# A change to a kernel

A Trainium2 kernel in raw Bass. Each change is traced through the code before it is run; then its result is given, and at the end why.

## The inputs

From the reference program:

~~~python
D_MODEL = 1024
BATCH = 1
SEQ = 2048
DEPTH = 1
DEC_BATCH = 8
DEC_SEQ = 4
PAST_LEN = 4096
PAGE_SIZE = 128
R_HEADS = 8
R_HEAD_DIM = 64
R_WIDTH = R_HEADS * R_HEAD_DIM
DECAY_RANK = 64
ICLR_RANK = 64
SHIFT_WIDTH = 3 * R_WIDTH + DECAY_RANK + ICLR_RANK
GN_EPS = 64e-5
A_HEADS = 8
A_KV_HEADS = 2
A_HEAD_DIM = 64
A_WIDTH = A_HEADS * A_HEAD_DIM
A_GROUP = A_HEADS // A_KV_HEADS
KV_WIDTH = A_KV_HEADS * A_HEAD_DIM
IDX_HEADS = 8
IDX_DIM = 32
TOPK_MAX = 256
Q_BLOCK = 128
PLE_DIM = 256
RMS_EPS = 1e-6
SPLITS = (SHIFT_WIDTH, R_WIDTH, A_WIDTH, KV_WIDTH, KV_WIDTH, IDX_HEADS * IDX_DIM, IDX_DIM, IDX_HEADS, A_WIDTH, D_MODEL, D_MODEL)
N_IN_COLS = SHIFT_WIDTH + R_WIDTH + 2 * A_WIDTH + 2 * KV_WIDTH + IDX_HEADS * IDX_DIM + IDX_DIM + IDX_HEADS + 2 * D_MODEL
kernel_name = "rwkv7_dsa_gated_hybrid_step"
_drawn_inputs = setup_inputs
def setup_inputs(seed: int = 0) -> dict:
    key = jax.random.key(seed)
    ks = jax.random.split(key, 32)
    f32 = jnp.float32
    nrm = lambda i, shape, scale: jax.random.normal(ks[i], shape, f32) * scale
    n_pages = PAST_LEN // PAGE_SIZE
    n_used = DEC_BATCH * n_pages
    n_phys = (n_used * 5) // 4
    perm = jax.random.permutation(ks[0], n_phys)
    page_table = perm[:n_used].reshape(DEC_BATCH, n_pages).astype(jnp.int32)
    return {
        'x_prompt': nrm(1, (BATCH, SEQ, D_MODEL), 1.0),
        'x_sample': nrm(2, (DEC_BATCH, DEC_SEQ, D_MODEL), 1.0),
        'p_prompt': nrm(3, (DEPTH, BATCH, SEQ, PLE_DIM), 1.0),
        'p_sample': nrm(4, (DEPTH, DEC_BATCH, DEC_SEQ, PLE_DIM), 1.0),
        'state_rwkv': nrm(5, (DEPTH, DEC_BATCH, R_HEADS, R_HEAD_DIM, R_HEAD_DIM), 0.5),
        'state_shift': nrm(6, (DEPTH, DEC_BATCH, SHIFT_WIDTH), 1.0),
        'cache_kv': nrm(7, (DEPTH, n_phys, PAGE_SIZE, 2, A_KV_HEADS, A_HEAD_DIM), 1.0),
        'cache_idx_k': nrm(8, (DEPTH, n_phys, PAGE_SIZE, IDX_DIM), 1.0),
        'page_table': page_table,
        'g_pre': 1.0 + nrm(9, (DEPTH, D_MODEL), 0.1),
        'w_in': nrm(10, (DEPTH, D_MODEL, N_IN_COLS), D_MODEL ** -0.5),
        'mu_shift': jax.random.uniform(ks[11], (DEPTH, SHIFT_WIDTH), f32),
        'w0': nrm(12, (DEPTH, R_WIDTH), 0.5),
        'w2': nrm(13, (DEPTH, DECAY_RANK, R_WIDTH), DECAY_RANK ** -0.5),
        'a0': nrm(14, (DEPTH, R_WIDTH), 0.1),
        'a2': nrm(15, (DEPTH, ICLR_RANK, R_WIDTH), ICLR_RANK ** -0.5),
        'k_k': 1.0 + nrm(16, (DEPTH, R_WIDTH), 0.1),
        'k_a': 1.0 + nrm(17, (DEPTH, R_WIDTH), 0.1),
        'r_k': nrm(18, (DEPTH, R_HEADS, R_HEAD_DIM), 0.1),
        'lnx_g': 1.0 + nrm(19, (DEPTH, R_WIDTH), 0.1),
        'lnx_b': nrm(20, (DEPTH, R_WIDTH), 0.01),
        'w_out_rwkv': nrm(21, (DEPTH, R_WIDTH, D_MODEL), R_WIDTH ** -0.5),
        'w_out_dsa': nrm(22, (DEPTH, A_WIDTH, D_MODEL), A_WIDTH ** -0.5),
        'w_out': nrm(23, (DEPTH, D_MODEL, D_MODEL), D_MODEL ** -0.5),
        'g_post': 1.0 + nrm(24, (DEPTH, D_MODEL), 0.1),
        'w_ple': nrm(25, (DEPTH, PLE_DIM, D_MODEL), PLE_DIM ** -0.5),
        'w_ple_gate': nrm(26, (DEPTH, D_MODEL, D_MODEL), D_MODEL ** -0.5),
    }
def setup_inputs(seed=0):
    import zlib
    import numpy as np
    out = dict(_drawn_inputs(seed))
    spreads = {}
    factors = {'k_k': 2.72, 'lnx_b': 8.0}
    for name, (base, spread) in spreads.items():
        noise = np.random.default_rng([zlib.crc32(name.encode()), seed]).standard_normal(out[name].shape)
        drawn = base * np.exp(spread * noise) if base else spread * noise
        out[name] = __import__('jax').numpy.asarray(drawn.astype(out[name].dtype))
    for name, factor in factors.items():
        out[name] = (out[name] * factor).astype(out[name].dtype)
    return out
~~~

## The kernel

This version passes the check below. Parts that the changes do not touch are left out, as marked.

~~~python
import concourse.bass as bass
import concourse.mybir as mybir
import numpy as np
from contextlib import ExitStack
F32 = mybir.dt.float32
BF16 = mybir.dt.bfloat16
I32 = mybir.dt.int32
U8 = mybir.dt.uint8
ALU = mybir.AluOpType
ACT = mybir.ActivationFunctionType
AX = mybir.AxisListType
D, T, PL = 1024, 2048, 256
SB, ST, PAST, PAGE = 8, 4, 4096, 128
NS = SB * ST
RH, HD, RW, SHIFT = 8, 64, 512, 1664
# ... lines 16 to 19 left out
P = 128
# ... lines 21 to 43 left out
LQ = L_S // 4
QUARTERS = [(slice(NS * j, NS * j + NS), slice(LQ * j, LQ * j + LQ)) for j in range(4)]
LOW = -3.0e38
class Chain:
# ... lines 48 to 53 left out
    def mark(self, ins):
        self.n += 1
        ins.then_inc(self.sem, 1)
# ... lines 57 to 63 left out
class Stage:
# ... lines 65 to 74 left out
    def sb(self, name, shape, dt=F32):
        return self.ctx.enter_context(self.nc.sbuf_tensor(f"{self.name}_{name}", shape, dt))
    def ps(self, name, shape=(P, 512), dt=F32):
        return self.ctx.enter_context(self.nc.psum_tensor(f"{self.name}_{name}", list(shape), dt))
# ... lines 79 to 110 left out
def stage_front(nc, t, k, h_t, z_t, z_s, w_idx, w_idx_s, scores, part):
    NPG = PAST // PAGE
    NPH = t["cache_idx_k"].shape[1]
    with Stage(nc, "fro") as s:
# ... lines 115 to 147 left out
        ident_ok, const_ok, zeroed, made = s.sem("ident_ok"), s.sem("const_ok"), s.sem("zeroed"), s.sem("made")
# ... lines 149 to 405 left out
        def _(act):
            def normalise(n):
# ... lines 408 to 416 left out
                if n >= 0:
# ... lines 418 to 421 left out
                    act.activation(xn[n % 2][0:m, :], x[0:m, n, :], ACT.Copy, scale=rstd[0:m, n:n + 1]).then_inc(scaled, 1)
            def evict(e, j, g):
# ... lines 424 to 431 left out
                act.activation(out[e % 3][0:width, 0:m], acc[e % 2][0:width, 0:m], ACT.Copy).then_inc(evicted, 1)
# ... lines 433 to 491 left out
        def _(dve):
# ... lines 493 to 503 left out
            for n in range(NT + 1):
# ... lines 505 to 508 left out
                for j in range(2):
                    dve.tensor_tensor(h_t[:, 4 * j:4 * j + 4, n * P:n * P + m],
                                      wk[2 * (n % 2) + j][:, 0:4 * m].rearrange("p (k c) -> p k c", c=m),
                                      g_pre[:, 4 * j:4 * j + 4, None].to_broadcast([P, 4, m]), ALU.mult).then_inc(put, 1)
# ... lines 513 to 541 left out
            for piece, bank in enumerate((wk[5], wk[0], wk[1])):
                c, n = 512 * piece, min(512, LQ - 512 * piece)
                dve.wait_ge(s_summed, piece + 1)
                dve.tensor_copy(part[:, c:c + n], bank[:, 0:n]).then_inc(part_ok, 1)
# ... lines 546 to 552 left out
            for b, sl, width in index_units():
                c = score_slice(b) + 512 * sl
                o = scores[:, c:c + width]
                for h in range(IH):
                    wh = w_idx[:, IH * b + h:IH * b + h + 1]
                    dve.wait_ge(relued, m + 1)
                    if h:
                        dve.wait_ge(summed, m)
                        ins = dve.scalar_tensor_tensor(o, rel[m % 8][:, 0:width], wh, o, ALU.mult, ALU.add)
                    elif sl == b // 4:
                        j = b % 4
                        ins = dve.scalar_tensor_tensor(o, rel[m % 8][:, 0:width], wh, k.causal[:, 384 - P * j:384 - P * j + width],
# ... lines 565 to 646 left out
class RwkvFeatures:
# ... lines 648 to 718 left out
    def squash(self, act, it):
        act.wait_ge(self.f_xs, it + 1)
        act.activation(self.tza[0:64, :], self.xs[0:64, 12, :], ACT.Tanh).then_inc(self.f_tanh, 1)
        act.activation(self.tza[64:P, :], self.xs[64:P, 12, :], ACT.Copy).then_inc(self.f_tanh, 1)
# ... lines 723 to 752 left out
class GroupNorm:
# ... lines 754 to 773 left out
    def half_tanh(self, act, it, zg):
        act.activation(self.gth[:, :, :], zg, ACT.Tanh, scale=0.5).then_inc(self.g_th, 1)
        act.wait_ge(self.g_th, it + 1)
        act.activation(self.gth[:, :, :], self.gth[:, :, :], ACT.Copy, scale=0.5).then_inc(self.g_half, 1)
# ... lines 778 to 812 left out
def stage_rwkv(nc, t, k, z_t, y_t, weights):
    C, H = 64, 32
    NC = P // C
    BLK = 2 * NC * 2
    GR = NC * 2
    with Stage(nc, "rwk") as s:
        E = [P, 4, P]
        w2a2 = s.sb("w2a2", [P, RW])
# ... lines 821 to 826 stand in the diff
        zg = [s.sb(f"zg{i}", E) for i in range(2)]
        xs = [s.sb(f"xs{i}", [P, 13, P]) for i in range(2)]
        tza = s.sb("tza", [64, P])
        kr, sq, th_w, th_a, mix, cum, kk, bs = (s.sb(n, E) for n in ("kr", "sq", "th_w", "th_a", "mix", "cum", "kk", "bs"))
# ... lines 831 to 834 left out
        kb, kbz = (s.sb(n, [P, 2, 4, P]) for n in ("kb", "kbz"))
        kbt = s.sb("kbt", [P, 2, NC, 4, C])
        vx = [s.sb(f"vx{i}", [P, NC, 4, C]) for i in range(2)]
        ar = [s.sb(f"ar{i}", [P, 4, NC, 2, C]) for i in range(3)]
        v_tok = [s.sb(f"v_tok{i}", [P, GR, P]) for i in range(3)]
        k_tok = [s.sb(f"k_tok{i}", [P, GR, P]) for i in range(2)]
        b_tok = [s.sb(f"b_tok{i}", [P, GR, P]) for i in range(2)]
        gram = [s.sb(f"gram{i}", [P, BLK, 2, 2, C]) for i in range(2)]
# ... lines 843 to 848 stand in the diff
        kept = s.sb("kept", [P, 2, 2, HD])
        y_tok = [s.sb(f"y_tok{i}", [P, NC, 2, 2, HD]) for i in range(2)]
        y_sum, y_var = s.sb("y_sum", [P, 8]), s.sb("y_var", [P, 8])
        y_c, y_sq = s.sb("y_c", [P, 8, HD]), s.sb("y_sq", [P, 8, HD])
# ... lines 853 to 857 left out
        xx, zz, qy, oo = (s.ps(n, [P, 2, 512]) for n in ("xx", "zz", "qy", "oo"))
        set_up, loaded, g_in, zeroed, step = (s.sem(n) for n in ("set_up", "loaded", "g_in", "zeroed", "step"))
        z_in, zg_in = s.sems("z_in", 2), s.sems("zg_in", 2)
        x1_ok, pm_ok, mixed, tanhed, kr_ok, squared, k_summed, clamped = (
            s.sem(n) for n in ("x1_ok", "pm_ok", "mixed", "tanhed", "kr_ok", "squared", "k_summed", "clamped"))
# ... lines 863 to 866 left out
        kbt_ok, rk_ok, b_summed, bs_ok, bonus_ok, bias_ok = (
            s.sem(n) for n in ("kbt_ok", "rk_ok", "b_summed", "bs_ok", "bonus_ok", "bias_ok"))
        v_turned, k_turned, b_turned, v_ok, k_ok, b_ok = (
            s.sem(n) for n in ("v_turned", "k_turned", "b_turned", "v_ok", "k_ok", "b_ok"))
        grammed, masked, p_ok, sq_ok, t_ok, acc1_ok, acc_ok = (
            s.sem(n) for n in ("grammed", "masked", "p_ok", "sq_ok", "t_ok", "acc1_ok", "acc_ok"))
        flipped, side_ok, side_c, corner_ok, inv_ok = (
            s.sem(n) for n in ("flipped", "side_ok", "side_c", "corner_ok", "inv_ok"))
        q_ok, q_copied, u_ok, u_copied, r_half, o_ok, st, keep, y_ok, y_copied = (
            s.sem(n) for n in ("q_ok", "q_copied", "u_ok", "u_copied", "r_half", "o_ok", "st", "keep", "y_ok", "y_copied"))
# ... lines 877 to 894 left out
        def half_of(e):
            return slice(HD * e, HD * e + HD)
        def fourth(x, h):
            return slice(C * x + H * h, C * x + H * h + H)
        def sub(h):
            return slice(H * h, H * h + H)
        def tokens(c):
            return slice(C * c, C * c + C)
        def block_no(e, c, p2):
            return 2 * NC * e + 2 * c + p2
        def lower(g):
            return g[:, :, 1, 0, :]
        FOURTHS = [(x, h) for h in range(2) for x in range(2)]
        HEADS = [(p2, x, e) for p2 in range(2) for x in range(2) for e in range(2)]
        ALONG = [(p2, e, x) for p2 in range(2) for e in range(2) for x in range(2)]
        ROUNDS = range(-3, NT + 1)
        def there(m):
            return 0 <= m < NT
        @block.sync
        def _(sp):
# ... lines 915 to 918 left out
            def free_z(m, i):
                if m:
                    sp.wait_ge(x1_ok, 2 * m - 1 + i)
                    sp.wait_ge(pm_ok, 2 * m - 1 + i)
            def load_gate(e, w):
                sp.dma_start(zg[e % 2][:, w, :], g_rows[:, w, e * P + 1:e * P + 1 + P]).then_inc(zg_in[e % 2], 16)
            for m in range(4):
# ... lines 926 to 929 left out
                if m == 0:
                    for p in range(4):
                        sp.dma_start(g_tok[half_of(p % 2), p // 2, :],
                                     t["lnx_g"][:, P * p:P * p + P].to_broadcast([C, P])).then_inc(g_in, 16)
            for n in range(NT):
# ... lines 935 to 938 left out
                sp.wait_ge(u_ok, NC * n + 1)
# ... lines 940 to 946 left out
                if n + 4 < NT:
# ... lines 948 to 951 left out
                    sp.wait_ge(u_ok, NC * n + 2)
# ... lines 953 to 965 left out
            for e in range(2):
                sp.dma_start(t["rwkv_prompt"].rearrange("l b (p two) v k -> two v (l b p) k", two=2)[e],
                             s_out[:, :, half_of(e)]).then_inc(wrote, 16)
            sp.wait_ge(wrote, 48)
            sp.wait_ge(weights.in_sbuf, 16 * weights.PIECES)
        @block.gpsimd
# ... lines 972 to 979 stand in the diff
                pool.wait_ge(z_in[i], 48 * m + 48)
                if m:
                    pool.wait_ge(mixed, 3 * m - 2 + 2 * i)
                pool.tensor_tensor(pm[:, w, :], zi[:, w, 0:P],
                                   k.param[:, r + w.start:r + w.stop, None].to_broadcast([P, w.stop - w.start, P]), ALU.mult).then_inc(pm_ok, 1)
            def end_keys(m):
# ... lines 986 to 988 left out
                    pool.wait_ge(k_turned, m)
                    pool.wait_ge(b_turned, m)
                for i in range(2):
# ... lines 992 to 1009 stand in the diff
                pool.tensor_tensor(kept[:, :, :, :], state[c % 2][:, :, :, :],
                                   p_end[n % 3][:, :, c].rearrange("p (h b) -> p b h", b=2)[:, :, :, None].to_broadcast([P, 2, 2, HD]),
                                   ALU.mult).then_inc(keep, 1)
# ... lines 1013 to 1018 left out
            def add_bonus(m):
# ... lines 1020 to 1025 left out
                pool.tensor_tensor(b[:, :, :], b[:, :, :], h_b[:, :, None].to_broadcast(E), ALU.add).then_inc(bias_ok, 1)
            def scale_y(e):
                pool.wait_ge(yn_ok, e + 1)
                pool.wait_ge(y_varied, e + 1)
                pool.tensor_tensor(y_g[:, :, :].rearrange("p (c b e) v -> p c (b e v)", c=NC, b=2), y_n[:, :, :].rearrange("p (c b e) v -> p c (b e v)", c=NC, b=2),
                                   g_tok[:, :, :].rearrange("p b f -> p (b f)")[:, None, :].to_broadcast([P, NC, 2 * P]), ALU.mult).then_inc(yg_ok, 1)
# ... lines 1032 to 1038 left out
            for n in ROUNDS:
                if there(n):
                    keep_state(n, 0)
                if there(n + 1):
                    end_keys(n + 1)
                if there(n + 3):
                    shifted(n + 3, 0)
                if there(n + 1):
                    first_product(n + 1)
                if there(n):
# ... lines 1049 to 1060 left out
        def _(pe):
# ... lines 1062 to 1079 left out
            def norms(m):
                pe.wait_ge(rnb_ok, m + 1)
                for p in range(4):
                    last = pe.transpose(zz[:, 1, P * p:P * p + P], rnb[:, 2 * p:2 * p + 2, :].rearrange("p e v -> p (e v)"), k.ident[:, :])
# ... lines 1084 to 1089 left out
            def turn_keys(m):
                pe.wait_ge(kbt_ok, 2 * m + 1)
# ... lines 1092 to 1097 left out
            def turn_rates(m):
                pe.wait_ge(kbt_ok, 2 * m + 2)
# ... lines 1100 to 1117 left out
            def grams(m, c):
                if c == 0:
                    pe.wait_ge(kbz_ok, m + 1)
                    pe.wait_ge(a_ok, m + 1)
                    pe.wait_ge(r_ok, m + 1)
# ... lines 1123 to 1142 stand in the diff
                for b in range(BLK):
                    for x, h in FOURTHS:
                        w = fourth(x, h)
                        by = pw[r % 2][w, b, sub(h)] if r == 0 else pw[r % 2][w, b, 0:H]
                        if r == 0:
                            src, at = low[w, b, sub(h)], slice(64 * b, 64 * b + H)
                        elif r < 4:
                            src, at = ta[r % 2][w, b, :, :].rearrange("p i c -> p (i c)"), slice(64 * b, 64 * b + 64)
                        else:
                            src, at = ta[r % 2][w, b, 1, :], slice(64 * b + H, 64 * b + 64)
                        last = pe.matmul(zz[w, 0, at], by, src, start=True, stop=True)
                last.then_inc(sq_ok, 1)
            def side(m):
                pe.wait_ge(flipped, m + 1)
                for b in range(BLK):
                    for x in range(2):
                        w = fourth(x, 0)
                        last = pe.matmul(zz[fourth(x, 1), 0, 64 * b:64 * b + H], lower(gram[m % 2])[w, b, sub(1)], pw[1][w, b, :],
                                         start=True, stop=True)
                last.then_inc(side_ok, 1)
            def corner(m):
                pe.wait_ge(side_c, m + 1)
# ... lines 1165 to 1172 stand in the diff
                    pe.wait_ge(v_ok, n + 1)
                    pe.wait_ge(masked, 4 * n + 4)
                for p2, e, x in ALONG:
                    last = pe.matmul(qy[half_of(x), e, 64 * p2:64 * p2 + 64], gram[n % 2][half_of(x), block_no(e, c, p2), 0, 0, :],
                                     v_tok[n % 3][half_of(x), 2 * c + p2, half_of(e)], start=(p2 == 0), stop=False, skip_group_check=True)
                return last
            def open_chunk(n, c):
# ... lines 1180 to 1187 left out
                for p2, x, e in HEADS:
                    last = pe.matmul(qy[half_of(x), e, 64 * p2:64 * p2 + 64], ar[n % 3][half_of(e), 2 * p2 + x, c, 0, :], now[half_of(e), x, p2, :],
# ... lines 1190 to 1193 left out
                for p2, x, e in HEADS:
                    pe.matmul(oo[half_of(e), x, 64 * p2:64 * p2 + 64], k_tok[n % 2][half_of(x), 2 * c + p2, half_of(e)],
                              v_tok[n % 3][half_of(x), 2 * c + p2, half_of(e)], start=(p2 == 0), stop=False, skip_group_check=True)
            def solve(n, c):
                m = NC * n + c
                pe.wait_ge(q_copied, m + 1)
                if c == 0:
                    pe.wait_ge(inv_ok, 2 * n + 2)
                for p2, e, x in ALONG:
                    last = pe.matmul(qy[half_of(x), e, P + 64 * p2:P + 64 * p2 + 64], inv[n % 2][half_of(x), block_no(e, c, p2), :],
                                     q_tok[m % 2][half_of(x), e, p2, :], start=False, stop=True, skip_group_check=True)
                last.then_inc(u_ok, 1)
            def take_in(n, c):
# ... lines 1207 to 1209 left out
                for p2, x, e in HEADS:
                    last = pe.matmul(oo[half_of(e), x, 64 * p2:64 * p2 + 64], b_tok[n % 2][half_of(x), 2 * c + p2, half_of(e)],
# ... lines 1212 to 1290 left out
        def _(act):
# ... lines 1292 to 1306 left out
            def raw_keys(m):
# ... lines 1308 to 1311 left out
                for j in range(4):
                    last = act.activation(kr[:, j, :], xs[m % 2][:, 4 + j, :], ACT.Copy, scale=par("k_k", j))
# ... lines 1314 to 1335 left out
                last.then_inc(mix_ok, 1)
            def exps(m):
                act.wait_ge(scanned, m + 1)
                if m:
# ... lines 1340 to 1346 stand in the diff
                    act.wait_ge(keep, NC * (m - 2))
                    act.wait_ge(kbt_ok, 2 * (m - 2))
                act.activation(p_end[m % 3][:, :, :], cum[:, :, C - 1::C], ACT.Exp, scale=decay_half()).then_inc(e_ok, 1)
            def root(m):
                act.wait_ge(clamped, m + 1)
                act.activation(nrm[:, :], nrm[:, :], ACT.Sqrt).then_inc(rooted, 1)
            def spread_norms(m):
# ... lines 1354 to 1356 left out
                act.activation(rnb[:, :, :], nrm[:, :, None].to_broadcast([P, 8, HD]), ACT.Copy).then_inc(rnb_ok, 1)
            def take_values(m):
# ... lines 1359 to 1361 left out
                act.activation(v_tok[m % 3][:, :, :], xx[:, 0, :].rearrange("p (c f) -> p c f", c=GR), ACT.Copy).then_inc(v_ok, 1)
            def take_keys(m):
# ... lines 1364 to 1366 left out
                act.activation(k_tok[m % 2][:, :, :], xx[:, 1, :].rearrange("p (c f) -> p c f", c=GR), ACT.Copy).then_inc(k_ok, 1)
            def take_rates(m):
                act.wait_ge(b_turned, m + 1)
                act.activation(b_tok[m % 2][:, :, :], xx[:, 1, :].rearrange("p (c f) -> p c f", c=GR), ACT.Copy, scale=-0.5).then_inc(b_ok, 1)
            def take_square(m, r):
                act.wait_ge(sq_ok, 5 * m + r + 1)
                act.activation(ta[(r + 1) % 2][:, :, 0, :], zz[:, 0, :].rearrange("p (b i c) -> p b i c", i=2, c=H)[:, :, 0, :], ACT.Copy)\
                   .then_inc(t_ok, 1)
            def take_side(m):
                act.wait_ge(side_ok, m + 1)
# ... lines 1377 to 1386 stand in the diff
                    act.wait_ge(bonus_ok, m)
                act.activation(flat(bs[:, :, :]), xx[:, 0, :], ACT.Copy, scale=0.5).then_inc(bs_ok, 1)
            def take_q(n, c):
                m = NC * n + c
                act.wait_ge(q_ok, m + 1)
                act.activation(q_tok[m % 2][:, :, :, :].rearrange("p e b v -> p e (b v)"), qy[:, :, 0:P], ACT.Copy).then_inc(q_copied, 1)
            def take_y(n, c):
# ... lines 1394 to 1397 left out
                act.activation(y_tok[n % 2][:, c, :, :, :].rearrange("p b e v -> p e b v"),
                               qy[:, :, 2 * P:3 * P].rearrange("p e (b v) -> p e b v", b=2), ACT.Copy).then_inc(y_copied, 1)
# ... lines 1400 to 1413 left out
            for n in ROUNDS:
                loop, inverse, features, inputs, norm = there(n), there(n + 1), there(n + 2), there(n + 3), there(n - 1)
# ... lines 1416 to 1463 left out
            act.activation(s_out[:, :, :], xx[0:HD, 0, :].rearrange("p (a c) -> p a c", a=4), ACT.Copy).then_inc(s_copied, 1)
        @block.vector
        def _(dve):
            chain = Chain(dve, step)
            for i, (name, by) in enumerate((("w0", 0.5), ("a0", 0.5), ("k_a", 0.5), ("k_a", 0.5), ("lnx_g", 0.5), ("lnx_b", 0.5))):
                r = PR[name][0]
                chain.mark(dve.tensor_scalar(half[:, i, :], k.param[:, r:r + 4], by, None, ALU.mult))
            r = PR["mu_shift"][0]
            chain.mark(dve.tensor_scalar(keep_mu[:, :], k.param[:, r:r + 13], -1.0, 1.0, ALU.mult, ALU.add))
            for p in range(4):
# ... lines 1474 to 1479 stand in the diff
                    chain.mark(dve.tensor_scalar(mask4[w, C * i:C * i + C], m[w, w], sign, None, ALU.mult))
            chain.catch_up()
            chain.mark(dve.tensor_tensor(half[:, 3, :], half[:, 3, :], k.one_ka[:, :], ALU.add))
            dve.wait_ge(g_in, 64)
            chain.mark(dve.tensor_scalar(g_tok[:, :, :], g_tok[:, :, :], 0.5, None, ALU.mult))
            chain.catch_up()
            dve.sem_inc(set_up, 1)
            def add_parts(m, i):
                w = X_PARTS[i]
                dve.wait_ge(x1_ok, 2 * m + i + 1)
                dve.wait_ge(pm_ok, 2 * m + i + 1)
# ... lines 1491 to 1504 left out
            def clamp(m):
# ... lines 1506 to 1508 left out
                dve.tensor_scalar(nrm[:, :], zz[:, 1, 0:8], 1e-24, None, ALU.max).then_inc(clamped, 1)
# ... lines 1510 to 1512 left out
            def unit_key(m):
# ... lines 1514 to 1517 left out
                dve.tensor_tensor(flat(kk[:, :, :]), flat(kr[:, :, :]), zz[:, 1, :], ALU.mult).then_inc(kk_ok, 1)
# ... lines 1519 to 1527 left out
                dve.tensor_tensor(kb[:, 0, :, :], xs[m % 2][:, 4:8, :], mix[:, :, :], ALU.mult).then_inc(kx_ok, 1)
            def scaled_keys(m):
                dve.wait_ge(e_ok, 3 * m + 2)
# ... lines 1531 to 1537 stand in the diff
            def scaled_rows(m):
                if m >= 3:
                    dve.wait_ge(y_ok, NC * (m - 2) + 1)
                a = ar[m % 3]
# ... lines 1542 to 1552 stand in the diff
            def first_power(m):
                dve.wait_ge(masked, 4 * m + 4)
# ... lines 1555 to 1583 stand in the diff
                if m >= 2:
                    dve.wait_ge(y_ok, m)
                dve.tensor_copy(u_tok[m % 2][:, :, :, :].rearrange("p e b v -> p e (b v)"), qy[:, :, P:2 * P]).then_inc(u_copied, 1)
            def next_state(n, c):
# ... lines 1588 to 1599 left out
            def centre_y(e):
# ... lines 1601 to 1603 left out
                dve.scalar_tensor_tensor(y_c[:, :, :], y_sum[:, :, None].to_broadcast([P, 8, HD]), -1.0 / HD,
# ... lines 1605 to 1613 left out
            def normal_y(e):
                dve.wait_ge(idev_ok, e + 1)
                dve.tensor_tensor(y_n[:, :, :], y_c[:, :, :], y_var[:, :, None].to_broadcast([P, 8, HD]), ALU.mult).then_inc(yn_ok, 1)
# ... lines 1617 to 1679 left out
class MergeWeights:
# ... lines 1681 to 1686 left out
    def room(self, name, shape):
        return self.ctx.enter_context(self.nc.sbuf_tensor(name, shape, F32, side="right"))
    def rows(self, name):
        return self.t[name][0].rearrange("(c p) d -> p c d", p=P)
    def load_piece(self, eng, i):
# ... lines 1692 to 1698 left out
        else:
            eng.dma_start(self.g_post[:, w], self.t["g_post"][:, w].to_broadcast([P, 2 * P])).then_inc(self.in_sbuf, 16)
def stage_merge(nc, t, k, z_t, z_s, y_t, y_s, weights, rest):
# ... lines 1702 to 1705 left out
    W = 2 * P
    with Stage(nc, "mrg") as s:
# ... lines 1708 to 1712 left out
        part = s.sb("part", [P, W])
# ... lines 1714 to 1720 left out
        after = q[:, :, :, :].rearrange("p q t c -> p (q t c)")
        y_tok = after[0:NS, 0:RW]
        g_y, g_sq, g_mean = (after[:, RW + 4 * NS * i:RW + 4 * NS * i + 4 * NS].rearrange("p (a c) -> p a c", a=4) for i in range(3))
        po, pw, pg = s.ps("po", [P, D]), s.ps("pw", [P, D]), s.ps("pg", [P, D])
# ... lines 1725 to 1728 left out
        o_ok, sq_ok, rms_ok, inv_ok, half, n_ok, x2_ok = (s.sem(n) for n in ("o_ok", "sq_ok", "rms_ok", "inv_ok", "half", "n_ok", "x2_ok"))
        p_ok, p_c, pw_ok, xt_ok, xt_c, g_ok, th_ok, s_ok, out_ok = (
            s.sem(n) for n in ("p_ok", "p_c", "pw_ok", "xt_ok", "xt_c", "g_ok", "th_ok", "s_ok", "out_ok"))
# ... lines 1732 to 1769 left out
        def _(sp):
# ... lines 1771 to 1774 left out
            for i, tile in enumerate(ORDER):
# ... lines 1776 to 1790 left out
                if i:
                    sp.wait_ge(p_ok, i)
# ... lines 1793 to 1825 left out
        def _(pe):
# ... lines 1827 to 1843 left out
            def norm(part, at):
# ... lines 1845 to 1850 left out
                else:
                    pe.wait_ge(gy_ok if part == 1 else gsq_ok, 1)
# ... lines 1853 to 1857 left out
            for i, tile in enumerate(ORDER):
# ... lines 1859 to 1876 left out
                last.then_inc(p_ok, 1)
# ... lines 1878 to 1904 left out
        def _(act):
# ... lines 1906 to 1924 left out
            for i, tile in enumerate(ORDER):
# ... lines 1926 to 1932 left out
                act.activation(sq[0:n, :], po[0:n, :], ACT.Square, scale=0.5, accum_out=ssq[0:n, 0:1]).then_inc(sq_ok, 1)
                act.wait_ge(sq_ok, i + 1)
                act.activation(rstd[0:n, 0:1], ssq[0:n, 0:1], ACT.Sqrt, bias=k.eps[0:n, :], scale=1.0 / D).then_inc(rms_ok, 1)
                act.wait_ge(p_ok, i + 1)
                if i:
                    act.wait_ge(pw_ok, i)
                act.activation(p_t[:, :, 0:n], pw[:, 0:2 * n].rearrange("p (c n) -> p c n", c=2), ACT.Copy).then_inc(p_c, 1)
# ... lines 1940 to 1942 left out
                act.activation(x_t[:, :, 0:n], pg[:, 0:KD * n].rearrange("p (c n) -> p c n", c=KD), ACT.Copy).then_inc(xt_c, 1)
# ... lines 1944 to 1950 left out
        def _(dve):
            def thanks(g):
                return sum(KD * (3 if SAMPLE in tiles else 1) for tiles in GROUPS[0:g])
            def merge(g, d):
# ... lines 1955 to 1968 left out
                dve.tensor_tensor(mrg[g % 2][:, d, 0:m], mrg[g % 2][:, d, 0:m], part[:, 0:m], ALU.add).then_inc(m_ok, 1)
# ... lines 1970 to 1999 left out
            def norm(part, at):
                dve.wait_ge(branched, at + 1)
                dve.wait_ge(m_ok, at)
                got = br[:, at % 2, 0:4 * NS].rearrange("p (a c) -> p a c", a=4)
                if part == 0:
                    dve.tensor_copy(g_y, got).then_inc(gy_ok, 1)
                    dve.wait_ge(gy_ok, 1)
                elif part == 1:
                    dve.tensor_scalar(g_mean, got, -1.0 / HD, None, ALU.mult).then_inc(mean_ok, 1)
                    dve.wait_ge(mean_ok, 1)
                else:
                    dve.tensor_scalar(g_mean, got, 1.0 / HD, GN_EPS, ALU.mult, ALU.add).then_inc(var_ok, 1)
# ... lines 2012 to 2018 left out
            def finish_norm():
# ... lines 2020 to 2025 left out
                dve.tensor_tensor(g_y, g_y, k.param[:, r:r + 4, None].to_broadcast([P, 4, NS]), ALU.mult).then_inc(scaled, 1)
# ... lines 2027 to 2030 left out
            def give(i):
# ... lines 2032 to 2034 left out
                dve.scalar_tensor_tensor(th[0:n, :], th[0:n, :], 1.0, pw[0:n, :], ALU.add, ALU.mult).then_inc(s_ok, 1)
# ... lines 2036 to 2042 left out
            for i, tile in enumerate(ORDER):
# ... lines 2044 to 2048 left out
                dve.reciprocal(rstd[0:n, 1:2], rstd[0:n, 0:1]).then_inc(inv_ok, 1)
                dve.wait_ge(inv_ok, i + 1)
# ... lines 2051 to 2065 left out
class AttendInputs:
    def __init__(self, nc, ctx):
        def sb(name, shape):
            return ctx.enter_context(nc.sbuf_tensor(name, shape, F32))
        self.kt, self.v = sb("att_kt", [P, T]), sb("att_v", [P, NT, P])
        self.qt = [sb(f"att_qt{i}", [P, 4, P]) for i in range(2)]
class SampleReady:
    PAGES = 60
    def __init__(self, nc, ctx):
        def sb(name, shape, dt=F32):
            return ctx.enter_context(nc.sbuf_tensor(name, shape, dt, side="right"))
# ... lines 2077 to 2086 left out
def stage_sample_start(nc, t, k, z_t, z_s, part, ahead, rest, early):
    QK = PAST // 4
    with Stage(nc, "sst") as s:
# ... lines 2090 to 2092 left out
        before, shift = s.sb("before", [SB, SHIFT]), s.sb("shift", [SB, SHIFT])
# ... lines 2094 to 2099 left out
        made, tab_in, masked, mask_out = s.sem("made"), s.sem("tab_in"), s.sem("masked"), s.sem("mask_out")
# ... lines 2101 to 2136 left out
        def _(pool):
# ... lines 2138 to 2140 left out
            pool.wait_ge(masked, 2)
# ... lines 2142 to 2174 left out
        def _(act):
# ... lines 2176 to 2179 left out
            act.activation(shift[:, :], pb[0:SB, 0:SHIFT], ACT.Copy).then_inc(shift_c, 1)
# ... lines 2181 to 2183 left out
            for n in range(0, 6, 2):
                act.wait_ge(turned, n + 1)
                act.activation(tok[:, :, PLACE[n], :], pb[0:NS, 512 * (n % 4):512 * (n % 4) + 512].rearrange("p (h c) -> p h c", h=RH),
                               ACT.Copy).then_inc(copied_a, 1)
        @block.vector
        def _(dve):
# ... lines 2190 to 2204 left out
            dve.tensor_copy(bias[:, :, 0:256].rearrange("p k (x i) -> p k x i", i=32),
                            whole[:, 0:QK].rearrange("p (x k i) -> p k x i", k=4, i=32)).then_inc(masked, 1)
            dve.tensor_copy(bias[:, :, 256:257].rearrange("p k o -> p (k o)"), whole[:, QK:QK + ST]).then_inc(masked, 1)
# ... lines 2208 to 2233 left out
def stage_sample_attend(nc, t, k, z_s, scores, y_s, early):
# ... lines 2235 to 2240 left out
    with Stage(nc, "sat") as s:
# ... lines 2242 to 2252 left out
        inv, share, o, o_2 = s.sb("inv", [NS, SB]), s.sb("share", [NS, SB, 2]), s.sb("o", [NS, HD]), s.sb("o_2", [NS, SB, 2, HD])
# ... lines 2254 to 2258 left out
        turned, scored, s_read, peaked, exped, exp_n, flipped, flip_n, copied, weighed, kept = (
            s.sem(n) for n in ("turned", "scored", "s_read", "peaked", "exped", "exp_n", "flipped", "flip_n", "copied", "weighed", "kept"))
# ... lines 2261 to 2288 left out
        def _(pe):
# ... lines 2290 to 2304 left out
            def turn_weights(b):
# ... lines 2306 to 2308 left out
                for x in range(GP):
                    last = pe.transpose(tp[:, P * x:P * x + P], prob[b % 2][:, x, :, :].rearrange("p k i -> p (k i)"), k.ident[:, :])
                    if x % 4 == 3:
                        last.then_inc(flipped, 1)
# ... lines 2313 to 2356 left out
        def _(act):
            load_pages(act, 2, 2)
            act.activation(th[:, :, :].rearrange("p j (b c) -> p j b c", c=ST), z_s[:, Z_GA:Z_GA + 4, :, 1:5], ACT.Tanh, scale=0.5).then_inc(tanhed, 1)
            for b in range(SB):
# ... lines 2361 to 2369 left out
                act.activation(pt_n[:, :], ps[0:ST, 0, PN], ACT.Copy).then_inc(copied, 1)
                for h in range(2):
                    act.wait_ge(flipped, 2 * b + h + 1)
                    act.activation(pt[:, 4 * h:4 * h + 4, :].rearrange("p x c -> p (x c)"), tp[:, 512 * h:512 * h + 512], ACT.Copy).then_inc(copied, 1)
# ... lines 2374 to 2380 left out
        def _(dve):
# ... lines 2382 to 2392 left out
            def peak_of(b):
# ... lines 2394 to 2398 left out
                dve.tensor_copy(peaks[:, :, :], peak[:, None, :].to_broadcast([1, 4, NS])).then_inc(peak_ok, 1)
# ... lines 2400 to 2418 left out
            def finish(b):
                dve.wait_ge(joined, b + 1)
                total = po[0:NS, JOIN]
                dve.reciprocal(inv[:, b:b + 1], total[:, P:P + 1]).then_inc(j_step, 1)
                dve.wait_ge(j_step, 3 * b + 1)
                dve.tensor_scalar(share[:, b, :], own[:, :], inv[:, b:b + 1], None, ALU.mult).then_inc(j_step, 1)
# ... lines 2425 to 2427 left out
                dve.scalar_tensor_tensor(o_2[:, b, :, :], total[:, None, HD:P].to_broadcast([NS, 2, HD]), share[:, b, 1:2],
                                         o[:, None, :].to_broadcast([NS, 2, HD]), ALU.mult, ALU.add).then_inc(o_ok, 1)
# ... lines 2430 to 2482 left out
def stage_attend(nc, t, k, z_t, z_s, scores, y_t, ahead, early):
    with Stage(nc, "att") as s:
# ... lines 2485 to 2507 left out
        inv_ok, tanhed, gated, y_done, stored = s.sem("inv_ok"), s.sem("tanhed"), s.sem("gated"), s.sem("y_done"), s.sems("stored", 2)
# ... lines 2509 to 2582 left out
        def _(pe):
# ... lines 2584 to 2607 left out
            def flip(i):
                _, n, _ = units[i]
                pe.wait_ge(inv_ok, n // 4 + 1)
# ... lines 2611 to 2630 left out
            flipped = 0
            for first in range(0, len(units), 2):
                group = [i for i in (first, first + 1) if i < len(units)]
                for i in group:
# ... lines 2635 to 2639 left out
                    elif kind == "flip":
                        flip(i)
                        flipped = i
# ... lines 2643 to 2659 left out
        def _(act):
            def exp(n):
                b, hh = pairs[n]
                act.wait_ge(topped, n + 1)
                if hh == 0 and b >= 2:
                    act.wait_ge(inv_ok, b - 1)
# ... lines 2666 to 2754 left out
def build(nc, t):
    z_t = nc.dram_tensor("z_t", [NB, P, T + 1], F32).ap()
    y_t = nc.dram_tensor("y_t", [2, 4, P, T], F32).ap()
    with ExitStack() as ctx:
        k = Constants()
        def const(name, shape, dt=F32):
            return ctx.enter_context(nc.sbuf_tensor(name, shape, dt))
# ... lines 2762 to 2776 left out
        part = brief.enter_context(nc.sbuf_tensor("part", [P, LQ], F32))
# ... lines 2778 to 2810 left out
        t[name] = nc.dram_tensor(f"out_{name}", shape, mb.dt.from_np(np.dtype("float32")), kind="ExternalOutput").ap()
# ... lines 2812 to 2814 left out
~~~

## The check

Each version is built for the chip and then run in the instruction-level simulator with its race detector on. The run must end, and the outputs must be finite and agree with the reference within bounds. A version can fail by a data race, a semaphore race, a deadlock, NaN or inf, wrong values, a read of memory that it has not written, or a refusal by the build. The simulator fills memory that was never written with NaN and refuses most reads of bytes that still belong to an earlier tile.

## Change 1, to the kernel above

~~~diff
--- before.py
+++ after.py
@@ -821,6 +821,7 @@
         half = s.sb("half", [P, 6, 4])
         keep_mu = s.sb("keep_mu", [P, 13])
         mask4, eye = s.sb("mask4", [P, 4 * C]), s.sb("eye", [P, H])
+        part = [s.sb(f"part{i}", [P, 1]) for i in range(2)]
         rheads = s.sb("rheads", [P, 4, P])
         g_tok = s.sb("g_tok", [P, 2, P])
         zi, pm = s.sb("zi", [P, 13, P + 1]), s.sb("pm", [P, 13, P])
@@ -843,6 +844,7 @@
         ta = [s.sb(f"ta{i}", [P, BLK, 2, H]) for i in range(2)]
         pw = [s.sb("pw0", [P, BLK, C]), s.sb("pw1", [P, BLK, H])]
         inv = [s.sb(f"inv{i}", [P, BLK, C]) for i in range(2)]
+        diag = pw[0][:, :, 0:H]
         q_tok = [s.sb(f"q_tok{i}", [P, 2, 2, HD]) for i in range(2)]
         u_tok = [s.sb(f"u_tok{i}", [P, 2, 2, HD]) for i in range(2)]
         state = [s.sb(f"state{i}", [P, 2, 2, HD]) for i in range(2)]
@@ -972,8 +974,6 @@
         def _(pool):
             pool.memset(state[0][:, :, :, :], 0.0).then_inc(st, 1)
             pool.memset(e_in[:, :, :, 0:1], 1.0).then_inc(zeroed, 1)
-            for i in range(2):
-                pool.memset(inv[i][:, :, :], 0.0).then_inc(zeroed, 1)
             def shifted(m, i):
                 w = X_PARTS[i]
                 r = PR["mu_shift"][0]
@@ -992,18 +992,8 @@
                     pool.tensor_tensor(kbt[:, i, :, :, :].rearrange("p c a t -> p a c t"), chunked(kbz[:, i, :, :]),
                                        p_end[m % 3][:, :, :, None].to_broadcast([P, 4, NC, C]), ALU.mult).then_inc(kbt_ok, 1)
             def first_product(m):
-                pool.wait_ge(masked, 4 * m + 4)
-                if m:
-                    pool.wait_ge(acc_ok, 4 * m)
-                if there(m + 2):
-                    pool.wait_ge(pm_ok, 2 * m + 5)
-                else:
-                    pool.wait_ge(kbt_ok, 2 * m + 2)
-                for i, (x, h) in enumerate(FOURTHS):
-                    w = fourth(x, h)
-                    pool.tensor_tensor(ta[1][w, :, 1, :], lower(gram[m % 2])[w, :, sub(h)], eye[w, None, :].to_broadcast([H, BLK, H]), ALU.add)\
-                        .then_inc(acc1_ok, 1)
-                    pool.wait_ge(acc1_ok, 4 * m + i + 1)
+                pool.wait_ge(acc1_ok, 2 * m + 1)
+                pool.tensor_tensor(ta[1][:, :, 1, :], ta[1][:, :, 1, :], eye[:, None, :].to_broadcast([P, BLK, H]), ALU.add).then_inc(acc1_ok, 1)
             def keep_state(n, c):
                 pool.wait_ge(st, NC * n + c + 1)
                 pool.wait_ge(e_ok, 3 * n + 3)
@@ -1123,20 +1113,24 @@
                     pe.wait_ge(clamped, min(m + 2, NT))
                     if m:
                         pe.wait_ge(inv_ok, 2 * m)
-                else:
-                    pe.wait_ge(masked, 4 * m + 2)
-                for i in range(2):
-                    for p2, x, e in HEADS:
-                        p = 2 * p2 + x
-                        last = pe.matmul(zz[half_of(x), e, 256 * p2 + P * i:256 * p2 + P * i + P], kbz[half_of(e), i, p, tokens(c)],
-                                         ar[m % 3][half_of(e), p, c, :, :].rearrange("p a c -> p (a c)"), start=True, stop=True)
-                last.then_inc(grammed, 1)
+                for e in range(2):
+                    if c:
+                        pe.wait_ge(masked, 4 * m + 1 + e)
+                    for i in range(2):
+                        for p2 in range(2):
+                            for x in range(2):
+                                p = 2 * p2 + x
+                                last = pe.matmul(zz[half_of(x), e, 256 * p2 + P * i:256 * p2 + P * i + P], kbz[half_of(e), i, p, tokens(c)],
+                                                 ar[m % 3][half_of(e), p, c, :, :].rearrange("p a c -> p (a c)"), start=True, stop=True)
+                    last.then_inc(grammed, 1)
             def square(m, r):
                 pe.wait_ge(p_ok, 5 * m + r + 1)
+                if r:
+                    pe.wait_ge(t_ok, 4 * m + min(r, 3))
                 if r == 0:
                     pe.wait_ge(masked, 4 * m + 4)
                 elif r == 1:
-                    pe.wait_ge(acc1_ok, 4 * m + 4)
+                    pe.wait_ge(acc1_ok, 2 * m + 2)
                 else:
                     pe.wait_ge(acc_ok, 4 * m + r - 1)
                 low = lower(gram[m % 2])
@@ -1165,8 +1159,8 @@
                 for b in range(BLK):
                     for x in range(2):
                         w = fourth(x, 1)
-                        last = pe.matmul(zz[fourth(x, 0), 0, 64 * b + H:64 * b + 64], ta[1][w, b, 0, :], inv[m % 2][w, b, sub(1)],
-                                         start=True, stop=True)
+                        pe.matmul(zz[fourth(x, 0), 0, 64 * b + H:64 * b + 64], ta[1][w, b, 0, :], diag[w, b, :], start=True, stop=True)
+                        last = pe.matmul(zz[w, 0, 64 * b + H:64 * b + 64], eye[w, :], diag[w, b, :], start=True, stop=True)
                 last.then_inc(corner_ok, 1)
             def begin_q(n, c):
                 if c == 0:
@@ -1340,7 +1334,7 @@
                     act.wait_ge(r_ok, m)
                     act.wait_ge(kbz_ok, m)
                 else:
-                    act.wait_ge(zeroed, 3)
+                    act.wait_ge(zeroed, 1)
                 act.activation(e_in[:, :, :, 1:C + 1], chunked(cum[:, :, :]), ACT.Exp, scale=decay_half()).then_inc(e_ok, 1)
                 act.activation(e_neg[:, :, :], cum[:, :, :], ACT.Exp, scale=-decay_half()).then_inc(e_ok, 1)
                 if m >= 3:
@@ -1377,10 +1371,10 @@
                 act.activation(ta[1][:, :, 0, :], zz[:, 0, :].rearrange("p (b i c) -> p b i c", i=2, c=H)[:, :, 0, :], ACT.Copy).then_inc(side_c, 1)
             def take_corner(m):
                 act.wait_ge(corner_ok, m + 1)
-                for x in range(2):
-                    w = fourth(x, 0)
-                    act.activation(inv[m % 2][w, :, sub(1)], zz[w, 0, :].rearrange("p (b i c) -> p b i c", i=2, c=H)[:, :, 1, :], ACT.Copy)\
-                       .then_inc(inv_ok, 1)
+                if m >= 2:
+                    act.wait_ge(u_ok, NC * (m - 1))
+                act.activation(inv[m % 2][:, :, sub(1)], zz[:, 0, :].rearrange("p (b i c) -> p b i c", i=2, c=H)[:, :, 1, :], ACT.Copy)\
+                   .then_inc(inv_ok, 1)
             def take_bonus(m):
                 act.wait_ge(b_summed, m + 1)
                 if m:
@@ -1474,6 +1468,10 @@
                 chain.mark(dve.tensor_scalar(rheads[:, p, :], k.heads[:, :], par("r_k", p), None, ALU.mult))
                 w = slice(H * p, H * p + H)
                 chain.mark(dve.tensor_copy(eye[w, :], k.ident[w, w]))
+            for h in range(2):
+                for x in range(2):
+                    for i in range(2):
+                        chain.mark(dve.memset(part[h][fourth(x, i), :], 1.0 if i == h else 0.0))
             for x in range(2):
                 w = half_of(x)
                 for i, (m, sign) in enumerate(((k.m_lt, 1.0), (k.m_le, 1.0), (k.m_lt, -0.5), (k.m_le, -0.5))):
@@ -1531,7 +1529,7 @@
                 dve.wait_ge(kka_ok, m + 1)
                 dve.wait_ge(kx_ok, m + 1)
                 if m:
-                    dve.wait_ge(grammed, m)
+                    dve.wait_ge(grammed, 4 * m)
                     dve.wait_ge(kbt_ok, 2 * m)
                 dve.tensor_tensor(kbz[:, :, :, :].rearrange("p i a c -> p i (a c)"), kb[:, :, :, :].rearrange("p i a c -> p i (a c)"),
                                   flat(e_neg[:, :, :])[:, None, :].to_broadcast([P, 2, 4 * P]), ALU.mult).then_inc(kbz_ok, 1)
@@ -1542,11 +1540,11 @@
                 dve.tensor_tensor(a[:, :, :, 0, :], e_in[:, :, :, 0:C], chunked(kk[:, :, :]), ALU.mult).then_inc(a_ok, 1)
                 dve.tensor_tensor(a[:, :, :, 1, :], e_in[:, :, :, 1:C + 1], chunked(xs[m % 2][:, 0:4, :]), ALU.mult).then_inc(r_ok, 1)
             def mask(m, c):
-                dve.wait_ge(grammed, 2 * m + c + 1)
                 if m >= 2 and c == 0:
                     dve.wait_ge(y_ok, NC * (m - 1) + 1)
                     dve.wait_ge(side_ok, m - 1)
                 for e in range(2):
+                    dve.wait_ge(grammed, 4 * m + 2 * c + e + 1)
                     dve.tensor_tensor(gram[m % 2][:, block_no(e, c, 0):block_no(e, c, 0) + 2, :, :, :].rearrange("p b i a t -> p b (i a t)"),
                                       zz[:, e, :].rearrange("p (b t) -> p b t", b=2), mask4[:, None, :].to_broadcast([P, 2, 4 * C]), ALU.mult)\
                        .then_inc(masked, 1)
@@ -1555,29 +1553,31 @@
                 if m:
                     dve.wait_ge(sq_ok, 5 * m)
                 dve.transpose(pw[0][:, :, :], lower(gram[m % 2])).then_inc(p_ok, 1)
+                if m:
+                    dve.wait_ge(acc_ok, 4 * m)
+                dve.scalar_tensor_tensor(ta[1][:, :, 1, :], lower(gram[m % 2])[:, :, sub(1)], part[1][:, :], lower(gram[m % 2])[:, :, sub(0)],
+                                         ALU.mult, ALU.add).then_inc(acc1_ok, 1)
             def got(r):
                 return zz[:, 0, :].rearrange("p (b i c) -> p b i c", i=2, c=H)[:, :, 1, :]
             def power(m, r):
-                dve.wait_ge(t_ok, 4 * m + min(r, 3) + 1)
+                dve.wait_ge(sq_ok, 5 * m + r + 1)
                 if r < 4:
-                    dve.transpose(pw[(r + 1) % 2][:, :, 0:H], ta[(r + 1) % 2][:, :, 0, :]).then_inc(p_ok, 1)
+                    if m and r == 0:
+                        dve.wait_ge(side_ok, m)
+                    dve.transpose(pw[(r + 1) % 2][:, :, 0:H], zz[:, 0, :].rearrange("p (b i c) -> p b i c", i=2, c=H)[:, :, 0, :]).then_inc(p_ok, 1)
                 if r:
-                    dve.wait_ge(sq_ok, 5 * m + r + 1)
                     if r == 1:
-                        dve.wait_ge(acc1_ok, 4 * m + 4)
+                        dve.wait_ge(acc1_ok, 2 * m + 2)
                     else:
                         dve.wait_ge(acc_ok, 4 * m + r - 1)
-                    if r < 4:
-                        dve.tensor_tensor(ta[(r + 1) % 2][:, :, 1, :], got(r), ta[r % 2][:, :, 1, :], ALU.add).then_inc(acc_ok, 1)
-                        return
+                    out = ta[(r + 1) % 2][:, :, 1, :] if r < 4 else diag
+                    dve.tensor_tensor(out, got(r), ta[r % 2][:, :, 1, :], ALU.add).then_inc(acc_ok, 1)
+                if r == 4:
+                    dve.wait_ge(acc_ok, 4 * m + 4)
+                    dve.transpose(pw[1][:, :, :], diag).then_inc(flipped, 1)
                     if m >= 2:
                         dve.wait_ge(u_ok, NC * (m - 1))
-                    for x, h in FOURTHS:
-                        w = fourth(x, h)
-                        last = dve.tensor_tensor(inv[m % 2][w, :, sub(h)], got(r)[w], ta[r % 2][w, :, 1, :], ALU.add)
-                    last.then_inc(acc_ok, 1)
-                    dve.wait_ge(acc_ok, 4 * m + 4)
-                    dve.transpose(pw[1][:, :, :], inv[m % 2][:, :, 0:H]).then_inc(flipped, 1)
+                    dve.tensor_scalar(inv[m % 2][:, :, sub(0)], diag, part[0][:, :], None, ALU.mult).then_inc(inv_ok, 1)
             def take_u(n, c):
                 m = NC * n + c
                 dve.wait_ge(u_ok, m + 1)
~~~

### Trace

1. Hunks in order.
- `part` is two [P, 1] SBUF tiles.
- `diag` aliases `pw[0][:, :, 0:H]`.
- The Pool memsets of `inv` go, and with them two `zeroed` increments.
- `first_product` becomes one Pool add into `ta[1][:, :, 1, :]`, with `acc1_ok` now 2 per m.
- `grams` splits by bank e, so `grammed` is now 4 per m.
- `square` gains a `t_ok` wait.
- `corner` reads `diag` and adds an `eye` matmul into quadrants (x,1).
- `exps` waits `zeroed` 1.
- `take_corner` copies all partitions of `inv` sub(1) in one instruction, with one `inv_ok`.
- `part` gets memsets.
- `scaled_keys` waits `grammed` 4m, and `mask` waits per e.
- `first_power` starts `ta[1]`.
- `power` waits `sq_ok` instead of `t_ok`, transposes straight from `zz` bank 0, ends in `diag`, and writes `inv` sub(0) with one `inv_ok`.

2. Is `inv` fully written without the memsets? `part[0]` is 1 on fourth(x,0) and 0 on fourth(x,1). So `dve.tensor_scalar(inv[m % 2][:, :, sub(0)], diag, part[0][:, :], ...)` gives the diagonal block above and zero below. `take_corner` writes sub(1) everywhere: the corner product on fourth(x,0), and on fourth(x,1) the product of `eye[w, :]` with `diag[w, b, :]`, which is `diag`. All four fourths are covered before `solve` waits `inv_ok` 2n+2. One increment from DVE and one from ACT make two per m. The writes wait `u_ok` NC*(m-1), the end of the solves of m-2.

3. Is the starting product right? `first_power` forms sub(1)*`part[1]` + sub(0) of `lower(gram)`. On fourth(x,0), `part[1]` is 0, which leaves sub(0). On fourth(x,1) it is sub(1)+sub(0), so sub(0) there must vanish. `side` takes the only off-diagonal block from `lower(gram)[fourth(x,0), sub(1)]`, and the mask is `m_lt`; the opposite block is masked to zero. Pool then adds `eye`. For m=0 the DVE increment makes `acc1_ok` 1, Pool waits 1 and makes 2, and `square` r=1 and `power` r=1 wait 2. For m=1 the values are 3 and 4. The counts agree.

4. `zeroed`: only the `e_in` memset remains, so a wait of 1 fits. `grammed`: for m=0, c=0 gives 1 and 2, c=1 gives 3 and 4; `mask` waits 4m+2c+e+1, and `scaled_keys` waits 4m, the total of the earlier chunks. For c=1, bank e is rewritten after `masked` 4m+1+e, the mask of that bank. These close.

5. `diag` lifetime. `power` r=4 writes `pw[0]` after `sq_ok` 5m+5, so `square` r=4 has read it. Could `first_power(m+1)` overwrite it while `corner(m)` reads? It waits `masked` 4m+8, which needs `grams(m+1, 0)`, which waits `inv_ok` 2(m+1). That count includes ACT's increment, which follows `corner_ok`. Closed. `pw[1]` at r=0 is held by `side_ok` m.

6. Legality. `zz` bank 0 seen as (b i c) has 8 blocks of 64 columns, and the sliced input [P, 8, 32] matches the output shape. DVE may read PSUM, with one PSUM input per instruction here. The memsets of `part` start at partitions 0, 32, 64 and 96. The matmuls in `corner` have K=32, and each output quadrant is fed from a single row tile.

7. Who orders `zz` bank 0 in the squaring rounds now? Two engines read it after each square of r=0 to 3: ACT in `take_square` (`act.wait_ge(sq_ok, 5 * m + r + 1)`, columns 64b..64b+31) and DVE in `power`, which now waits the same `sq_ok` value. Before, DVE waited `t_ok` 4m+r+1 first, after ACT's read. The two reads are now unordered on one bank and on the same quadrants. The Trainium skill's PSUM page says that two engines on one bank × quadrant collide, ScalarE reads against VectorE reads included. Whether the simulator counts two reads is not settled by any printed line, so the PE writes need checking too.

8. PE writes after those reads. `square` r waits `p_ok` 5m+r+1 (the DVE transpose of round r-1), `acc_ok` 4m+r-1 for r ≥ 2, and `t_ok` 4m+min(r,3). For m=0:
- r=1 waits `t_ok` 1, which is `take_square` 0.
- r=2 waits 2, which is `take_square` 1.
- r=3 waits 3, which is `take_square` 2.
- r=4 waits min(4,3) = 3, which is again `take_square` 2.

Is there a `take_square` 3? The removed wait `t_ok` 4m+min(r,3)+1 asked for 4m+4 at r=3, so the passing code makes four increments per m, and the base 4m still assumes four. ACT's round loop is left out and is not in the diff, so the fourth read remains.

9. Follow `take_square(0, 3)`: released by `sq_ok` 4, it reads columns 64b..64b+31 of bank 0. `square(0, 4)` needs `p_ok` 5, `acc_ok` 3 and `t_ok` 3. `p_ok` 5 comes from the DVE transpose at r=3, which now waits only `sq_ok` 4. In the old code that transpose waited `t_ok` 4, so ACT's read was ordered before `square` 4. Now `square` 4 writes columns 64b+32..64b+63 of the same bank while ACT may be reading it: different bytes, one bank.

10. Do later writes overlap by bytes? `side(0)` writes `zz[fourth(x, 1), 0, 64 * b:64 * b + H]`, exactly columns that `take_square(0, 3)` reads, on those partitions. `side` waits `flipped` 1. `flipped` comes from DVE after `acc_ok` 4, which follows `sq_ok` 5, which follows `square` 4, which waits `t_ok` 3. No link in that chain includes `t_ok` 4. ACT's queue is in order, but the next printed wait on a later ACT result is `corner`'s `side_c`, after `side` has written. So nothing printed orders ACT's read against PE's write.

11. Could another call order them? Between `square` 4 and `side` the PE loop may run loop work whose waits are on ACT increments, such as `q_copied`; those call orders are left out. In round -1 there is no loop work for `there(-1)`, so inverse 0 has less between its steps. An accidental order in every round is not shown.

12. Remaining places. `take_corner` reads after `corner_ok`, and the next PE writes to bank 0 wait `inv_ok`. `take_side` reads after `side_ok`, and `corner` waits `side_c`. The removed Pool waits (`masked`, `acc_ok`) pass to DVE: `first_power` has `masked` 4m+4 and `acc_ok` 4m. The Pool waits on `pm_ok` and `kbt_ok` have no printed reader that depends on `acc1_ok`.

13. Weighing. The arithmetic and counts hold, so wrong values, stale memory and deadlock are unlikely. The dropped `t_ok` 4m+4 leaves ACT's fourth read of `zz` bank 0 unordered against `square` r=4 (bank) and `side` (bytes), and DVE and ACT now read one bank together. The forecast is a data race on `zz`; the remaining doubt is left-out PE waits that could happen to order it.

Verdict before the run: it fails with a data race (chance of passing: 30 in 100).

### Result

The version failed with a data race.

~~~text
PsumBankConflict: PSUM bank conflict (core 0): Activation READ(rwk_zz) and the earlier DVE READ(rwk_zz) both use PSUM bank 2, partitions 0-31, and nothing orders them: the earlier instruction is DVE instruction #2758 and engine Activation is only synchronized with DVE instructions through #2754.
Prior Instruction I-32167 : DVE StreamTranspose wait:S[rwk_sq_ok]>=1 out=[dt.float32@rwk_pw1_set:[[256, 128], [1, 256]]] in=[dt.float32@rwk_zz_set:[[1024, 128], [64, 8], [1, 32]]]  update:S[rwk_p_ok]++1
Current Instruction I-30587 : ACT Activation wait:S[rwk_sq_ok]>=1 out=[dt.float32@rwk_ta1_set:[[512, 128], [64, 8], [1, 32]]] in=[dt.float32@rwk_zz_set:[[1024, 128], [64, 8], [1, 32]], 0, 1, 0] func=ActivationFunctionType.Copy  update:S[rwk_t_ok]++1
  F
~~~

## Trying a fix

Step 7 found it: with `rwk_sq_ok` >= 1, the DVE transpose (#2758) and ACT's `take_square` read `rwk_zz`, PSUM bank 2, partitions 0-31, while ACT knows DVE only through #2754. Restoring `power`'s `t_ok` wait orders both readers and also closes steps 9 and 10.

~~~diff
--- before.py
+++ after.py
@@ -1562,4 +1562,5 @@
             def power(m, r):
                 dve.wait_ge(sq_ok, 5 * m + r + 1)
+                dve.wait_ge(t_ok, 4 * m + min(r, 3) + 1)
                 if r < 4:
                     if m and r == 0:
~~~

DVE reads bank 0 only after ACT's copy of that round; `p_ok` and `flipped` then carry `t_ok` on to `square` r=4 and `side`. The transpose still reads `zz` directly. The wait existed before change 1 with the same counts, so a deadlock is unlikely. The risk is a second fault hidden by the first, such as a left-out reader that relied on the Pool waits removed from `first_product`. A pass is more likely than not. Chance of passing: 78 in 100.

The patched version passed the check.

The pass confirms the added wait; the patched version was not run on a chip. It cures the fault and keeps the transpose reading `zz`. It gives up the overlap of the two reads at r=0 to 3; at r=4 it adds no order. `take_square` could be mended instead, with `p_ok` 5m+2 at r=0 and `acc_ok` 4m+r after, but `square` r=4 would then need `t_ok` 4m+4 too. That form was not run, and whether it could deadlock rests on the left-out call orders of ACT, DVE and PE.

## Why change 1 failed

The deciding rule is in the message and agrees with the Trainium skill's page on PSUM: two engines on one bank and 32-partition quadrant collide, ScalarE reads with VectorE reads included, and colliding readers mostly get wrong data. Before the change, `t_ok`, ACT's own increment, held DVE back, and the transpose read the SBUF copy `ta`. A chip would be harmed whenever the two reads overlap.

The trace in hindsight. The forecast was right. Step 7 decided it and left open whether the simulator counts two reads; the message settles that it does. Its "4m+r+1" for the old wait holds up to r=3; at r=4 `min(r, 3)` keeps it at 4m+4. Steps 8 to 10 follow a second fault, the fourth `take_square` read against `square` 4 and `side`, which no run showed, since the check stopped at r=0. Those steps and step 11 rest in part on left-out ACT and PE calls. The patched version lacks this second fault: `power` r=3 waits `t_ok` 4 at m=0 before its transpose gives `p_ok` 5.

To carry over. When a wait on another engine's copy out of PSUM is replaced by a wait on the producing matmul, and the waiting engine accesses that PSUM bank itself, check whether both engines now access the same bank and quadrant unordered; two reads count.
